# A change to a kernel

A Trainium2 kernel in raw Bass. Each change is traced through the code before it is run; then its result is given, and at the end why.

## The inputs

From the reference program:

~~~python
D_MODEL = 2048
BATCH = 1
SEQ = 256
DEPTH = 2
MIX = D_MODEL
D_MLA = MIX // 2
D_CONV = MIX - D_MLA
N_HEADS = 8
NOPE_DIM = 128
ROPE_DIM = 64
V_DIM = D_MLA // N_HEADS
QK_DIM = NOPE_DIM + ROPE_DIM
Q_LORA = 512
KV_LORA = 256
ROPE_THETA = 10000.0
Q_BLOCK = 128
CONV_K = 31
IN_COLS = Q_LORA + KV_LORA + ROPE_DIM + D_MLA + 2 * D_CONV + D_CONV
EPS = 1e-6
DEPTH_2 = 1
GRID_W = 64
D_MIX = D_MODEL
NH_A = 4
DH_A = D_MIX // 2 // NH_A
W_A = NH_A * DH_A
NH_B = 8
DH_B = (D_MIX - W_A) // NH_B
W_B = NH_B * DH_B
CHUNK = 64
WIN_ROWS_MAX = 8
WIN_COLS = 16
D_FF = ((8 * D_MODEL // 3 + 255) // 256) * 256
CONV_W = 3
N_MOD = 6
N_GATES = 4 * NH_A
IN_SIZES = (W_A, W_A, W_A, W_A, N_GATES, W_B, W_B, W_B)
IN_COLS_2 = sum(IN_SIZES)
IN_SPLITS = tuple(int(s) for s in np.cumsum(IN_SIZES)[:-1])
_drawn_inputs = setup_inputs
def setup_inputs(seed=0):
    out = dict(first_inputs(seed))
    for name, value in second_inputs(seed + 1).items():
        if name != "x":
            out[name + "_2"] = value
    return out
def setup_inputs(seed=0):
    import zlib
    import numpy as np
    out = dict(_drawn_inputs(seed))
    spreads = {}
    factors = {'ada_b': 2.794,
     'q_lat_g': 8.0,
     'kv_lat_g': 3.987,
     'q_norm_g': 8.0,
     'k_norm_g': 8.0,
     'glu_b': 8.0,
     'dw_b': 5.653,
     'conv_ln_g': 3.042,
     'conv_ln_b': 8.0,
     'b_pw': 5.612,
     'g_norm1_2': 8.0,
     'g_head_a_2': 45.2,
     'rpb_2': 8.0,
     'g_norm2_2': 8.0,
     'conv_b_2': 23.698,
     'g_final_2': 8.595}
    for name, (base, spread) in spreads.items():
        noise = np.random.default_rng([zlib.crc32(name.encode()), seed]).standard_normal(out[name].shape)
        drawn = base * np.exp(spread * noise) if base else spread * noise
        out[name] = __import__('jax').numpy.asarray(drawn.astype(out[name].dtype))
    for name, factor in factors.items():
        out[name] = (out[name] * factor).astype(out[name].dtype)
    return out
~~~

## The kernel

This version passes the check below. Parts that the changes do not touch are left out, as marked.

~~~python
from contextlib import ExitStack
import math
import concourse.bass as bass
from concourse import mybir
F32 = mybir.dt.float32
F32R = mybir.dt.float32r
I32 = mybir.dt.int32
ALU = mybir.AluOpType
ACT = mybir.ActivationFunctionType
AX_X = mybir.AxisListType.X
P = 128
T = 256
TT = T // P
DM = 2048
KT = DM // P
LAYERS = 2
NH = 8
NOPE, ROPE, QLORA, KVLORA = 128, 64, 512, 256
QK = NOPE + ROPE
HALF = ROPE // 2
DC = 1024
CT = DC // P
TAPS = 31
# ... lines 24 to 26 left out
GRID = 64
ROWS = T // GRID
# ... lines 29 to 31 left out
CB = 256
UK = 4
UNIT = UK * CB
RAW, PARTS = 8, 4
GROUP = 2048
AC = 1024
AU = KT * GROUP // AC
ASLOTS = 4
FSLOTS = 8
PAD = 2 * GRID - 1
HEADS_AHEAD = 4
MLSTM_FIRST = 3
MEAN_STEPS = (2, 8, 13)
LAST_MEAN_STEP = 1
VAR_STEP = 3
# ... lines 47 to 54 stand in the diff
ROPE_THETA = 10000.0
ROUND = 1.5 * 2.0 ** 23
PI_IN = 3.1415925
TWO_PI = (6.28125, 1.93500518798828125e-3, 3.01991598195675e-7)
class Product:
    def __init__(self, name, weights, blocks, cols, units, body, kind, hi, lo, col, ada=None, early=False):
        self.name, self.weights, self.blocks, self.cols = name, weights, blocks, cols
        self.native, self.unsplit = lo is None, 0
        self.units, self.body, self.kind, self.hi, self.lo = units, body, kind, hi, lo
        self.col, self.ada = col, ada
        self.early = early
        self.u0 = self.b0 = 0
    def unit(self, i, k, u):
        per = self.body * len(self.units)
        fixed = self.u0 + k * len(self.units) + u
        return i * per + fixed, fixed
def program(nc, a, out):
    ctx = ExitStack()
    base = -(-nc.sbuf_base // 32) * 32
    with ctx:
        def at(name, kb, shape, dt=F32):
            return nc.alloc_sbuf_tensor_at(name, shape, dt, offset=base + int(kb * 1024))
        def sem(name):
            return ctx.enter_context(nc.semaphore(name))
# ... lines 79 to 84 left out
        h_hi = at("h_hi", 80, [P, KT, T], F32R)
        h_lo = at("h_lo", 96, [P, KT, T], F32R)
# ... lines 87 to 95 left out
        par = at("par", 113, [P, 564])
        mod = at("mod", 115.25, [P, 12, KT])
# ... lines 98 to 101 left out
        c_act = at("c_act", 118 + 224 / 1024, [P, 2, KT])
# ... lines 103 to 110 left out
        ada_raw = at("ada_raw", W0, [P, ASLOTS, AC])
        ada_first = at("ada_first", 96, [P, FSLOTS - ASLOTS, AC])
        ada_acc = at("ada_acc", W0 + 16, [P, GROUP])
# ... lines 114 to 120 left out
        krope = at("krope", W0 + 31.5, [P, TT, ROPE])
# ... lines 122 to 131 left out
        UW = TAPS - 1 + T
        u_pad = at("u_pad", W1 + 16, [P, CT, UW])
# ... lines 134 to 147 left out
        sig = at("sig", W2 + 24, [P, 2, T])
# ... lines 149 to 155 left out
        kbT = at("kbT", B1 + 16, [P, NH, T])
        vb_tok = at("vb_tok", B1 + 24, [P, TT, DC])
        bias = at("bias", B1 + 32, [P, 2, NH, ROWS, GRID])
# ... lines 159 to 162 left out
        kaT = at("kaT", B1 + 24, [P, CT, T])
        va_tok = at("va_tok", B1 + 32, [P, TT, DC])
        ada_acc9 = at("ada_acc9", B1 + 48, [P, GROUP])
        oaT = at("oaT", B1 + 40, [P, CT, T])
# ... lines 167 to 196 left out
        g_free = [sem("g_free0"), sem("g_free1")]
        ada_loaded = [sem(f"ada_loaded{s}") for s in range(FSLOTS)]
        w_hi_done = sem("w_hi_done")
        w_split = sem("w_split")
# ... lines 201 to 206 stand in the diff
        ident_zero = sem("ident_zero")
        ident_done = sem("ident_done")
        ones_done = sem("ones_done")
        mask_done = sem("mask_done")
        silu_done = sem("silu_done")
        stat_ready = sem("stat_ready")
# ... lines 213 to 219 left out
        gap_summed = sem("gap_summed")
# ... lines 221 to 242 left out
        o_read = sem("o_read")
# ... lines 244 to 250 left out
        bias_masked = sem("bias_masked")
# ... lines 252 to 271 left out
        full = [(k, UK) for k in range(0, KT, UK)]
        prods = []
        def product(*args, **kw):
            g = Product(*args, **kw)
            if prods:
                g.u0 = prods[-1].u0 + prods[-1].blocks * len(prods[-1].units)
                g.b0 = prods[-1].b0 + prods[-1].blocks
                g.unsplit = prods[-1].unsplit + prods[-1].native * prods[-1].blocks * len(prods[-1].units)
            prods.append(g)
            return g
        def plain(start):
            return lambda i, k, B: start + (i * B + k) * CB
        O_ROPE, O_GATE = QLORA + KVLORA, QLORA + KVLORA + ROPE
        O_U, O_CG = O_GATE + DC, O_GATE + 3 * DC
        G = {}
        for l in range(LAYERS):
# ... lines 288 to 297 stand in the diff
            G["q", l] = product("q", a["w_q_up"][l], 4, 2 * QK, [(0, 2), (2, 2)], 4, "b",
                                lat[:, 0:4, :], None, lambda i, k, B: (i * B + k) * 2 * QK,
                                ada=(3 + 3 * l, 16, 1))
            G["pw", l] = product("pw", a["w_pw"][l], 4, CB, full[0:2], 4, "a", conv, None, plain(0),
                                 ada=(3 + 3 * l, 24, 1))
            G["outca", l] = product("outca", a["w_out"][l, DC:2 * DC], 4, CB, full[0:2], 4, "a", cgate, None, plain(0),
                                    ada=(4 + 3 * l, 0, 2))
            G["outcb", l] = product("outcb", a["w_out"][l, DC:2 * DC], 4, CB, full[0:2], 4, "a", cgate, None, plain(DM // 2),
                                    ada=(4 + 3 * l, 16, 2))
            G["outm", l] = product("outm", a["w_out"][l, 0:DC], 8, CB, full[0:2], 4, "a", m_hi, m_lo, plain(0))
        w2 = a["w_in_2"][0]
# ... lines 309 to 320 stand in the diff
        G["out2a"] = product("out2a", a["w_out_2"][0, 0:DC], 8, CB, full[0:2], 4, "a", hA_hi, hA_lo,
                             plain(0))
        G["upa"] = product("upa", a["w_up_2"][0], 2 * UP_FIRST, CB, full, 2, "a", h_hi, h_lo,
                           lambda i, k, B: i * CB + (1 - k) * DFF, ada=(11, 0, 0.5), early=True)
        G["upb"] = product("upb", a["w_up_2"][0], FT - 2 * UP_FIRST, CB, full, 2, "a", h_hi, h_lo,
                           lambda i, k, B: UP_FIRST * CB + i * CB + (1 - k) * DFF, early=True)
        G["down"] = product("down", a["w_down_2"][0], 8, CB,
                            [(k * FT // 12, (k + 1) * FT // 12 - k * FT // 12) for k in range(12)], 2, "a", G_hi, G_lo,
                            plain(0))
        after = {id(g): n for g, n in zip(prods, prods[1:] + [None])}
        PA, PB, PC = 236, 348, 476
# ... lines 332 to 338 left out
        for l in range(LAYERS):
            uses += ([f"norm{l}"] if l else []) + [f"mod{2 + 3 * l}", f"lat_q{l}", f"lat_kv{l}", f"mean{l}", f"var{l}",
# ... lines 341 to 344 left out
        USE = {n: i for i, n in enumerate(uses)}
        def stat_write(pe, use):
            if USE[use]:
                pe.wait_ge(stat_read, USE[use])
        def stat_wait(e, use):
            e.wait_ge(stat_ready, USE[use] + 1)
        X_TR, PAR_TR, KR_TR, QK_TR, Y_TR = 0, 8, [11, 28], [12, 29], 45
# ... lines 352 to 361 left out
        def acc_of(n):
            return {1: ada_acc1, 9: ada_acc9}.get(n, ada_acc)
# ... lines 364 to 397 left out
        def wait_loaded(e, g, i, k, u):
            per, fixed = g.body * len(g.units), g.unit(0, k, u)[1]
            e.wait_ge(w_loaded[fixed % RAW], i * (16 * per // RAW) + 16 * (fixed // RAW + 1))
        def wait_full(e, g, i, k):
            e.wait_ge(w_used, g.unit(i, k, len(g.units) - 1)[0] + 1)
        def wait_out(e, g):
            for p in range(2):
                e.wait_ge(g_free[p], 2 * ((g.b0 + g.blocks + 1 - p) // 2))
        def half(g, k, q):
            if g.kind == "s":
                return banks_g[(g.b0 + k) % 2][0][0:g.cols, 0:T]
            cols = T if g.kind == "a" else g.cols
            return banks_g[(g.b0 + k) % 2][q][:, 0:cols]
        def freed(ins, g, k):
            ins.then_inc(g_free[(g.b0 + k) % 2], 1)
        def wait_read(e, g, i, k, q):
            e.wait_ge(g_free[(g.b0 + k) % 2], i * g.body + (2 * ((g.b0 + k) // 2) + q + 1))
        def tile_of(t, i, k, q, B, first=0):
            return t[:, bass.ds(i * (2 * B) + (2 * k + q + first), 1), :].rearrange("p a b -> p (a b)")
# ... lines 417 to 424 left out
        def ada_pieces(before, u, units):
            if before is None or before[0].ada is None:
                return []
            g, i, k = before
            n, j0, each = g.ada
            per = int(g.body * len(g.units) * each)
            fixed = [j0 + f for v in units_beside(before, u, units) for f in range(math.ceil(v * each), math.ceil((v + 1) * each))]
            return [(n, i * per + f, i * (per // 2) + f // 2, f, i * (per // ASLOTS) + ((AU * (n - 2) + f) // ASLOTS + 2 * AU // FSLOTS + 1))
                    for f in fixed]
        block = ctx.enter_context(nc.Block())
        @block.sync
        def _(sp):
            def ada_load_first(n, j):
                w, grp, _ = groups[n]
                slot, c0 = (AU * n + j) % FSLOTS, grp * GROUP + j % 2 * AC
                src = w.rearrange("(p m) n -> p m n", m=KT)[:, j // 2:j // 2 + 1, c0:c0 + AC]
                sp.dma_start(first_slot(slot), src).then_inc(ada_loaded[slot], 16)
            def ada_load(n, m, fixed):
                w, grp, _ = groups[n]
                slot, c0 = fixed % ASLOTS, grp * GROUP + fixed % 2 * AC
                src = w.rearrange("(p m) n -> p m n", m=KT)[:, bass.ds(m, 1), c0:c0 + AC]
                sp.dma_start((ada_late if n == 11 else ada_raw)[:, slot:slot + 1, :], src).then_inc(ada_loaded[slot], 16)
            def load(g, i, k, before=None, _=None, __=None):
                if g is G["upa"] and before[0] is not g:
                    sp.wait_ge(hA_ready, NHA)
                for u, (k0, nk) in enumerate(g.units):
                    n, fixed = g.unit(i, k, u)
# ... lines 452 to 455 left out
                    dst = w_raw[:, fixed % RAW, 0:nk * g.cols].rearrange("p (k n) -> p k n", k=nk)
                    sp.dma_start(dst, src).then_inc(w_loaded[fixed % RAW], 16)
                    for m, j, row, f, _ in ada_pieces(before, u, len(g.units)):
                        if before[0] is G["upa"]:
                            wait_full(sp, G["out2a"], 1, G["out2a"].body - 1)
                        sp.wait_ge(ada_used, j + (AU * m - ASLOTS + 1))
                        ada_load(m, row, f)
            for n in range(2):
                for j in range(AU):
                    if n or j >= FSLOTS:
                        sp.wait_ge(ada_used, AU * n + j - FSLOTS + 1)
# ... lines 467 to 477 left out
        def _(pool):
# ... lines 479 to 487 left out
            pool.memset(eps_t[:], EPS)
            pool.memset(ones[:], 1.0).then_inc(ones_done, 1)
            link(pool.memset(causal[:], 0.0))
            for t in range(TT):
# ... lines 492 to 506 stand in the diff
                ins = pool.affine_select(out=lower[:, t, :], in_=lower[:, t, :], compare_op=ALU.is_ge,
                                         fill=FAR, base=-P * t, pattern=[[1, T]], channel_multiplier=-1)
            ins.then_inc(mask_done, 1)
            nrow = NH * (2 * WIN_ROWS - 1)
# ... lines 511 to 517 left out
            for r in range(ROWS):
                g0 = GRID * (r % 2)
                for h in range(NH):
                    src = bass.AP(rpb_pad.tensor, (h * (2 * WIN_ROWS - 1) + WIN_ROWS - 1 - r) * PAD,
                                  [[1, GRID], [PAD, ROWS], [1, GRID]])
                    pool.dma_start(bias[g0:g0 + GRID, r // 2, h], src).then_inc(bias_loaded, 16)
            pool.wait_ge(bias_loaded, 16 * ROWS * NH)
            every = bias[:].rearrange("p t h r c -> p (t h r) c")
            nv, near, outer = 2 * NH * ROWS, WIN_COLS // 2, GRID - WIN_COLS
            for g0 in range(0, P, GRID):
                left = every[g0:g0 + GRID, :, 0:outer]
                link(pool.affine_select(out=left, in_=left, compare_op=ALU.is_ge, fill=FAR,
                                        base=near - (GRID - 1), pattern=[[0, nv], [1, outer]],
                                        channel_multiplier=1))
                right = every[g0:g0 + GRID, :, WIN_COLS:GRID]
                ins = pool.affine_select(out=right, in_=right, compare_op=ALU.is_ge, fill=FAR,
# ... lines 534 to 539 stand in the diff
                                    pattern=[[-1, NHA], [0, P]], channel_multiplier=1))
# ... lines 541 to 548 stand in the diff
            def link(ins):
                steps[0] += 1
                ins.then_inc(act_step, 1)
                act.wait_ge(act_step, steps[0])
            act.dma_start(c_raw[:, 0, :], a["c"][0].rearrange("(p m) -> p m", m=KT)).then_inc(c_loaded, 16)
# ... lines 554 to 556 left out
            act.activation(c_act[:], c_raw[:], ACT.Silu).then_inc(silu_done, 1)
# ... lines 558 to 570 left out
            def tr_copy(n, dst):
                act.wait_ge(tr_ready, n + 1)
                sz = 1
                for d in dst.shape[1:]:
                    sz *= d
                src = ring3[n % 3][0:dst.shape[0], 0:sz]
# ... lines 577 to 582 stand in the diff
                    if done is not None and u == len(g.units) - 1 > 0:
                        done()
                    if not g.native:
                        if fixed >= PARTS:
                            act.wait_ge(w_used, n - PARTS + 1)
                        wait_loaded(act, g, i, k, u)
# ... lines 589 to 594 stand in the diff
                if done is not None and len(g.units) == 1:
                    done()
            def halves(g, dst, func, bias_of=None, view=lambda x: x, beside=None):
                def finish(i, k):
                    wait_full(act, g, i, k)
                    for q in range(2):
                        kw = {} if bias_of is None else {"bias": bias_of(i, k, q)}
                        freed(act.activation(dst(i, k, q), view(half(g, k, q)), func, **kw), g, k)
                ahead(act, g, prep, finish, beside)
            def narrow(g, dst):
                def finish(i, k):
                    wait_full(act, g, i, k)
                    for q in range(2):
                        cols = slice(q * P, (q + 1) * P)
                        freed(act.activation(dst[:, cols], half(g, k, 0)[:, cols], ACT.Copy), g, k)
                ahead(act, g, prep, finish)
            def norm_root(r, buf):
# ... lines 612 to 616 left out
                act.activation(rstd[:, 0, :], stat[:, 0:T], ACT.Sqrt, scale=1.0 / DM,
                               bias=eps_t[:]).then_inc(stat_read, 1)
            def norm(r, buf, shift):
                if r:
                    norm_root(r, buf)
                if shift is not None:
                    for t in range(KT):
                        act.wait_ge(t_ready, KT * r + t + 1)
                        act.activation(h_hi[:, t, :], buf[:, t, :], ACT.Identity,
                                       bias=mod[:, shift, t:t + 1]).then_inc(h_hi_ready, 1)
# ... lines 627 to 635 left out
            def attention(at_, lg, pt):
                def stage(_, s):
# ... lines 638 to 647 left out
                    if 0 <= h < NH:
                        n = NH * at_ + h
                        act.wait_ge(pt_ready, n + 1)
                        act.activation(pt[:, n % 2], bankT[:].rearrange("p (t q) -> p t q", t=TT),
                                       ACT.Copy).then_inc(pt_out, 1)
                return stage
            def split_hi(src, hi):
                act.activation(hi, src, ACT.Copy).then_inc(mix_hi_done, 1)
# ... lines 656 to 658 left out
            tr_copy(PAR_TR, par[:, 0:PB])
            tr_copy(PAR_TR + 1, par[:, PB:PB + 216])
# ... lines 661 to 665 left out
            for l in range(LAYERS):
                p0 = 118 * l
                norm(l, scr, 3 * l)
                g = G["lat", l]
                def full_copy(_, v, l=l):
                    if v < KT // 2:
                        for t in (2 * v, 2 * v + 1):
                            ins = act.activation(h_full[:, t, :], scr[:, t, :], ACT.Identity, bias=mod[:, 3 * l, t:t + 1])
                        if v == KT // 2 - 1:
                            ins.then_inc(h_full_ready, 1)
                halves(g, lambda i, k, q: lat[:, 2 * k + q, :], ACT.Copy, beside=full_copy)
                wait_out(act, G["lat", l])
# ... lines 678 to 691 stand in the diff
                    stat_wait(act, use)
                    ins = act.activation(rstd[:, s, :], stat[:, 0:T], ACT.Sqrt, scale=1.0 / n, bias=eps_t[:])
                    ins.then_inc(stat_read, 1)
                ahead(act, G["ub", l], prep, lambda i, k: gate_of_u(i, k, G["ub", l]))
                halves(G["gate", l], lambda i, k, q: gate[:, 2 * k + q, :], ACT.Silu)
                halves(G["cgate", l], lambda i, k, q: cgate[:, 2 * k + q, :], ACT.Silu)
                g = G["kv", l]
                def kv_out(i, k, g=g):
                    wait_full(act, g, i, k)
                    for q in range(2):
                        src = half(g, k, q)
                        act.activation(k_tok[:, q, k, 0:NOPE], src[:, 0:NOPE], ACT.Copy)
                        freed(act.activation(v_tok[:, q, k * P:(k + 1) * P], src[:, NOPE:2 * NOPE], ACT.Copy), g, k)
                ahead(act, g, prep, kv_out)
                link(act.activation(k_tok[:, :, :, NOPE:QK], krope[:].unsqueeze(2).to_broadcast([P, TT, NH, ROPE]), ACT.Copy))
                act.activation(k_sq[:], k_tok[:].rearrange("p t h d -> p (t h) d"), ACT.Square).then_inc(qk_squared, 1)
                act.wait_ge(stat_read, USE[f"mean{l}"] + 1)
                act.activation(ln_sq[:], conv[:], ACT.Square).then_inc(ln_squared, 1)
                def qk_root(s, l=l):
                    act.wait_ge(qk_ss, 2 * l + s + 1)
                    act.activation(ss[:, s, :], ss[:, s, :], ACT.Sqrt, scale=1.0 / QK,
                                   bias=eps_t[:]).then_inc(qk_std, 1)
                def channel_norm(_, n, l=l, p0=p0):
                    if n == VAR_STEP + 1:
                        stat_wait(act, f"var{l}")
                        act.activation(rstd[:, 0, :], stat[:, 0:T], ACT.Sqrt, scale=1.0 / DC,
                                       bias=eps_t[:]).then_inc(stat_read, 1)
                    if n == VAR_STEP + 3:
                        for c in range(CT):
                            if c % 4 == 0:
                                act.wait_ge(ln_scaled, 2 * l + c // 4 + 1)
                            act.activation(conv[:, c, :], conv[:, c, :], ACT.Silu, scale=par[:, p0 + 94 + c:p0 + 95 + c],
                                           bias=par[:, p0 + 102 + c:p0 + 103 + c]).then_inc(un_ready, 1)
# ... lines 725 to 731 left out
                for b in range(16):
                    dst = (qnT, knT, qrT, krT)[b // 4]
                    tr_copy(QK_TR[l] + b, dst[0:(P, ROPE)[b // 8], 2 * (b % 4):2 * (b % 4) + 2, :])
                attend = attention(l, logit, probT)
                def attend_and_split(_, s, l=l, attend=attend):
                    attend(0, s)
                    if s >= STAGES:
                        act.wait_ge(o_read, NH * (l + 1))
                        j = 4 * (s - STAGES)
                        if j < CT:
                            split_hi(gate[:, j:j + 4, :], m_hi[:, j:j + 4, :])
                ahead(act, G["outca", l], prep, none, attend_and_split)
                ahead(act, G["outcb", l], prep, none, lambda _, s: attend_and_split(_, s + HALF_STEPS))
                squares(G["outm", l], l + 1)
# ... lines 746 to 759 stand in the diff
                    act.wait_ge(rows_ready, 1)
                    act.wait_ge(gate_bias_loaded, 16)
                    for d in range(2):
                        act.activation(i_row[:, d, :], bankT[0:NHA, d * T:(d + 1) * T], ACT.Identity,
                                       bias=g_bias[:, 2 * d:2 * d + 1])
                        ins = act.activation(f_row[:, d, :], bankS[0:NHA, d * T:(d + 1) * T], ACT.Identity,
                                             bias=g_bias[:, 2 * d + 1:2 * d + 2])
                    link(ins)
                    link(act.activation(l_row[:], f_row[:], ACT.Abs))
                    link(act.activation(l_row[:], l_row[:], ACT.Exp, scale=-1.0))
                    act.activation(l_row[:], l_row[:], ACT.Ln, bias=1.0).then_inc(soft_ready, 1)
                elif s == MLSTM_FIRST:
                    stat_wait(act, "cols")
                    act.activation(a_col[:].rearrange("p d t h -> p (d t h)"), stat[:, 0:4 * NHA], ACT.Copy).then_inc(stat_read, 1)
                    act.wait_ge(stat_read, USE["cols"] + 1)
                h, d = divmod(s - MLSTM_FIRST, 3)
                if 0 <= h < NHA and d < 2:
# ... lines 777 to 780 left out
                    act.activation(floor_[:, d, :], bankT[:, T:2 * T], ACT.Exp, scale=-1.0).then_inc(decay_done, 1)
# ... lines 782 to 790 left out
            def head_root(h):
                stat_wait(act, f"hA{h}")
                act.activation(hstd[:, h % 2, :], stat[:, 0:T], ACT.Sqrt, scale=1.0 / DHA,
                               bias=eps_t[:]).then_inc(stat_read, 1)
# ... lines 795 to 803 left out
            def glu_act(i, k, g, i0):
                for q in range(2):
                    if k == 0:
                        wait_read(act, g, i, 0, q)
                        act.activation(glu[:, q, :], glu[:, q, :], ACT.Gelu,
                                       bias=par[:, bass.ds(i * 2 + 2 * i0 + PB + 40 + q, 1)]).then_inc(glu_out, 1)
                    else:
                        wait_read(act, g, i, 1, q)
                        act.activation(tile_of(G_hi, i, 0, q, 1, 2 * i0), glu[:, q, :], ACT.Copy).then_inc(G_hi_done, 1)
# ... lines 813 to 819 left out
        def _(dve):
# ... lines 821 to 825 left out
            def ada_zero(n):
                dve.memset(acc_of(n)[:], 0.0).then_inc(ada_zeroed, 1)
                dve.wait_ge(ada_zeroed, n + 1)
            def ada_add(n, j, m, fixed, rounds):
                slot, acc = fixed % ASLOTS, acc_of(n)[:, fixed % 2 * AC:(fixed % 2 + 1) * AC]
                dve.wait_ge(ada_loaded[slot], rounds * 16)
                if n or j >= 2:
                    dve.wait_ge(ada_used, j + (AU * n - 1))
                dve.scalar_tensor_tensor(out=acc, in0=(ada_late if n == 11 else ada_raw)[:, slot, :],
                                         scalar=c_act[:, 0 if n < 6 else 1, bass.ds(m, 1)],
                                         in1=acc, op0=ALU.mult, op1=ALU.add).then_inc(ada_used, 1)
            def mod_out(n):
                stat_wait(dve, f"mod{n}")
                b = groups[n][2]
                ins = dve.tensor_tensor(mod[:, n, :], stat[:, 0:KT], par[:, b:b + KT], ALU.add)
                ins.then_inc(stat_read, 1)
                dve.wait_ge(stat_read, USE[f"mod{n}"] + 1)
            def ada_start(n):
                for j in range(AU):
                    slot, c = (AU * n + j) % FSLOTS, slice(j % 2 * AC, (j % 2 + 1) * AC)
                    acc = acc_of(n)[:, c]
                    dve.wait_ge(ada_loaded[slot], 16 * ((AU * n + j) // FSLOTS + 1))
                    if n or j >= 2:
                        dve.wait_ge(ada_used, j + (AU * n - 1))
                    dve.scalar_tensor_tensor(out=acc, in0=first_slot(slot)[:, 0, :], scalar=c_act[:, 0, j // 2:j // 2 + 1],
                                             in1=acc, op0=ALU.mult, op1=ALU.add).then_inc(ada_used, 1)
            def prep(g, i, k, before=None, beside=None, done=None):
                for u, (k0, nk) in enumerate(g.units):
                    n, fixed = g.unit(i, k, u)
                    if done is not None and u == len(g.units) - 1 > 0:
                        done()
                    if not g.native:
                        dve.wait_ge(w_hi_done, n + 1 - g.unsplit)
                        sz = nk * g.cols
# ... lines 860 to 877 stand in the diff
                link(dve.reciprocal(rstd[:, 0, :], rstd[:, 0, :]))
            def norm(r, buf, gain, scale, shift):
                if r:
                    norm_root(r)
                if r in GAP_MOD:
                    dve.wait_ge(gap_summed, r)
                    b = groups[GAP_MOD[r]][2]
                    link(dve.tensor_tensor(mod[:, GAP_MOD[r], :], bankO[:, 0:KT], par[:, b:b + KT], ALU.add))
                if scale is not None:
                    link(dve.scalar_tensor_tensor(out=gainA[:], in0=mod[:, scale, :], scalar=1.0,
                                                  in1=par[:, gain:gain + KT], op0=ALU.add, op1=ALU.mult))
                    per_tile = gainA[:]
                else:
                    per_tile = par[:, gain:gain + KT]
                for t in range(KT + 2):
# ... lines 893 to 895 left out
                    if t >= 2 and shift is not None:
# ... lines 897 to 901 left out
            def attention(at_, lg, scale, mask_of, finish):
                def stage(_, s):
# ... lines 904 to 922 left out
                    if 0 <= h < NH:
                        dve.wait_ge(o_ready, NH * at_ + h + 1)
                        finish(h, bankO[:, 0:T]).then_inc(o_read, 1)
# ... lines 926 to 931 left out
            def residual(g, n, first=0, r=None):
                if r is not None:
                    dve.memset(sq_of[r][:, 1:3], 0.0).then_inc(sq_summed, 1)
                def finish(i, k):
                    if r is not None:
# ... lines 937 to 939 left out
                        dve.tensor_tensor(total, total, sq_of[r][:, (k + 1) % 2], ALU.add).then_inc(sq_summed, 1)
                    wait_full(dve, g, i, k)
                    for q in range(2):
                        x = tile_of(xT, i, k, q, g.body, first)
                        ins = dve.scalar_tensor_tensor(out=x, in0=half(g, k, q), scalar=col_of(mod[:, n, :], i, k, q, g.body, first),
# ... lines 945 to 956 left out
            link(dve.tensor_scalar(turns, ang, 0.5 / math.pi, ROUND, ALU.mult, ALU.add))
            link(dve.tensor_scalar(turns, turns, ROUND, None, ALU.subtract))
            for part in TWO_PI:
                link(dve.scalar_tensor_tensor(out=ang, in0=turns, scalar=-part, in1=ang, op0=ALU.mult, op1=ALU.add))
            link(dve.tensor_scalar(ang, ang, PI_IN, -PI_IN, ALU.min, ALU.max))
            link(dve.tensor_scalar(cosT[:], ang, 0.5 * math.pi, None, ALU.add))
            link(dve.tensor_scalar(turns, cosT[:], PI_IN, -2.0 * math.pi, ALU.is_gt, ALU.mult))
            link(dve.tensor_tensor(turns, turns, cosT[:], ALU.add))
            dve.tensor_scalar(turns, turns, PI_IN, -PI_IN, ALU.min, ALU.max).then_inc(rope_reduced, 1)
            dve.wait_ge(tr_read, PAR_TR + 3)
            norm_root(0)
# ... lines 968 to 974 stand in the diff
                p0 = 118 * l
                norm(l, scr, p0 + 48, 3 * l + 1, 3 * l)
                through(G["lat", l])
                through(G["krope", l])
# ... lines 979 to 992 stand in the diff
                mod_out(3 * l + 2)
                dve.wait_ge(stat_read, USE[f"lat_kv{l}"] + 1)
                link(dve.reciprocal(rstd[:], rstd[:]))
                for j in range(6):
                    ins = dve.scalar_tensor_tensor(out=lat[:, j, :], in0=lat[:, j, :], scalar=par[:, p0 + 64 + j:p0 + 65 + j],
                                                   in1=rstd[:, 0 if j < 4 else 1, :], op0=ALU.mult, op1=ALU.mult)
                ins.then_inc(lat_ready, 1)
                through(G["ub", l], lambda i, k: value_of_u(i, k, G["ub", l]))
                def convolve(steps, l=l, p0=p0):
                    for n in steps:
                        pair, k = divmod(n, TAPS)
                        for c in range(2):
                            ch = 2 * pair + c
                            acc, src = conv[:, ch, :], u_pad[:, ch, k:k + T]
                            w = dwT[:, l, ch, k:k + 1]
                            if k == 0:
                                ins = dve.tensor_scalar(acc, src, w, par[:, p0 + 86 + ch:p0 + 87 + ch], ALU.mult, ALU.add)
                            else:
                                dve.wait_ge(conv_tap, CT * TAPS * l + 2 * (n - 1) + c + 1)
                                ins = dve.scalar_tensor_tensor(out=acc, in0=src, scalar=w, in1=acc,
                                                               op0=ALU.mult, op1=ALU.add)
                            ins.then_inc(conv_tap, 1)
                wait_out(dve, G["ub", l])
# ... lines 1016 to 1021 left out
                dve.wait_ge(conv_tap, CT * TAPS * (l + 1))
                mean = stat[:, 0:T].unsqueeze(1).to_broadcast([P, CT, T])
                dve.scalar_tensor_tensor(out=conv[:], in0=mean, scalar=-1.0 / DC, in1=conv[:], op0=ALU.mult,
                                         op1=ALU.add).then_inc(stat_read, 1)
# ... lines 1026 to 1028 left out
                def qk_scale(s, x, gain, l=l):
                    dve.wait_ge(qk_std, 2 * l + s + 1)
                    link(dve.reciprocal(ss[:, s, :], ss[:, s, :]))
                    for t in range(TT):
                        for h in range(NH):
                            ins = dve.scalar_tensor_tensor(out=x[:, t, h, :], in0=x[:, t, h, :],
# ... lines 1035 to 1037 left out
                def qk_rotate(s, x, l=l):
# ... lines 1039 to 1044 left out
                    for j, (u, v) in enumerate(((x1, cos), (x2, sin), (x2, cos), (x1, sin))):
                        ins = dve.tensor_tensor(ropet[:, j], u, v, ALU.mult)
                    link(ins)
                    dve.tensor_tensor(x1, ropet[:, 0], ropet[:, 1], ALU.subtract)
                    dve.tensor_tensor(x2, ropet[:, 2], ropet[:, 3], ALU.add).then_inc(qk_ready, 1)
                def channel_norm(_, n, l=l):
                    if n == VAR_STEP + 2:
                        dve.wait_ge(stat_read, USE[f"var{l}"] + 1)
# ... lines 1053 to 1091 left out
            wait_out(dve, G["vb"])
            dve.wait_ge(bias_masked, 2)
# ... lines 1094 to 1124 left out
            def head_decay(n):
                dve.wait_ge(row_bcast, n + 1)
                dve.tensor_tensor(decay[:, n % 2], bankT[:, 0:T].unsqueeze(1).to_broadcast([P, TT, T]),
                                  (lower, causal)[n % 2][:], ALU.add).then_inc(decay_in, 1)
# ... lines 1129 to 1133 left out
            def head_output(n):
# ... lines 1135 to 1139 left out
                dve.wait_ge(stat_read, USE[f"den{h}_{d}"] + 1)
# ... lines 1141 to 1143 left out
                dst = hA[:, 2 * h:2 * h + 2, :] if d == 0 else htmp[:]
                dve.tensor_tensor(dst, pairT(bankO[:]), inv, ALU.mult).then_inc(num_read, 1)
                dve.wait_ge(num_read, n + 1)
                if d:
                    dve.tensor_tensor(hA[:, 2 * h:2 * h + 2, :], hA[:, 2 * h:2 * h + 2, :], htmp[:], ALU.add).then_inc(hA_done, 1)
# ... lines 1149 to 1169 left out
            def head_norm(h):
                dve.wait_ge(stat_read, USE[f"hA{h}"] + 1)
                link(dve.reciprocal(hstd[:, h % 2, :], hstd[:, h % 2, :]))
                for c in (2 * h, 2 * h + 1):
                    ins = dve.scalar_tensor_tensor(out=hA[:, c, :], in0=hA[:, c, :], scalar=par[:, PB + c:PB + c + 1],
# ... lines 1175 to 1188 left out
            def glu_dve(i, k, g, i0):
                wait_full(dve, g, i, k)
                for q in range(2):
                    if k == 0:
                        src, acc = half(g, k, q), glu[:, q, :]
                        w = [par[:, bass.ds(i * 2 + 2 * i0 + first + q, 1)] for first in (PB + 84, PC, PC + FT)]
                        dve.tensor_scalar(acc, src, w[1], None, ALU.mult).then_inc(glu_tap, 1)
                        dve.wait_ge(glu_tap, i * 4 + (4 * i0 + 2 * q + 1))
                        dve.scalar_tensor_tensor(out=acc[:, 1:T], in0=src[:, 0:T - 1], scalar=w[0], in1=acc[:, 1:T],
                                                 op0=ALU.mult, op1=ALU.add).then_inc(glu_tap, 1)
                        dve.wait_ge(glu_tap, i * 4 + (4 * i0 + 2 * q + 2))
                        ins = dve.scalar_tensor_tensor(out=acc[:, 0:T - 1], in0=src[:, 1:T], scalar=w[2],
                                                       in1=acc[:, 0:T - 1], op0=ALU.mult, op1=ALU.add)
                        freed(ins, g, k)
                    else:
                        dve.wait_ge(glu_out, i * 2 + (2 * i0 + q + 1))
                        ins = dve.tensor_tensor(glu[:, q, :], glu[:, q, :], half(g, k, q), ALU.mult)
                        freed(ins, g, k)
                if k == 1:
                    for q in range(2):
                        dve.wait_ge(G_hi_done, i * 2 + (2 * i0 + q + 1))
                        dve.tensor_tensor(tile_of(G_lo, i, 0, q, 1, 2 * i0), glu[:, q, :],
                                          tile_of(G_hi, i, 0, q, 1, 2 * i0).bitcast(F32), ALU.subtract).then_inc(G_ready, 1)
# ... lines 1212 to 1218 left out
        def _(pe):
            def multiply(g, beside=None, ready=None, by_tile=False):
                def step(i, k):
# ... lines 1222 to 1224 left out
                    for u, (k0, nk) in enumerate(g.units):
                        n, fixed = g.unit(i, k, u)
# ... lines 1227 to 1257 left out
            def summed(use, tiles, cols=T):
# ... lines 1259 to 1261 left out
                last.then_inc(stat_ready, 1)
            def reduce_mod(n):
                pe.wait_ge(ada_used, AU * (n + 1))
                stat_write(pe, f"mod{n}")
                acc = acc_of(n)
                for t in range(KT):
                    last = pe.matmul(stat[:, t:t + P], acc[:, t * P:(t + 1) * P], ones[:], start=True, stop=True)
                last.then_inc(stat_ready, 1)
            def norm_first(buf):
# ... lines 1271 to 1274 left out
                last.then_inc(stat_ready, 1)
            def norm(r):
# ... lines 1277 to 1284 left out
                if r in GAP_MOD:
                    pe.wait_ge(ada_used, AU * (GAP_MOD[r] + 1))
# ... lines 1287 to 1290 left out
                last.then_inc(stat_ready, 1)
                if r in GAP_MOD:
                    mod_tiles(range(GAP_FIRST, KT)).then_inc(gap_summed, 1)
# ... lines 1294 to 1297 left out
            def attention(at_, scores, v_of, lg, pt, skip=False):
                def stage(_, s):
# ... lines 1300 to 1304 left out
                    if 0 <= h < NH:
                        n = NH * at_ + h
                        pe.wait_ge(pt_out, n + 1)
                        if h:
                            pe.wait_ge(o_read, n)
# ... lines 1310 to 1329 left out
            for b in range(8):
                dst = tr_bank(X_TR + b)
# ... lines 1332 to 1338 left out
            for b, ss_ in enumerate(((0, 1, 2), (3, 4))):
                dst = tr_bank(PAR_TR + b)
# ... lines 1341 to 1346 left out
            dst = tr_bank(PAR_TR + 2)
# ... lines 1348 to 1355 left out
            for l in range(LAYERS):
# ... lines 1357 to 1361 left out
                wait_out(pe, G["krope", l])
                dst = tr_bank(KR_TR[l])
# ... lines 1364 to 1373 left out
                def mean(pair, l=l):
                    if pair == 0:
                        stat_write(pe, f"mean{l}")
                    pe.wait_ge(conv_tap, CT * TAPS * l + 2 * TAPS * (pair + 1))
                    for c in (2 * pair, 2 * pair + 1):
                        last = pe.matmul(stat[:, 0:T], ones[:], conv[:, c, :], start=(c == 0), stop=(c == CT - 1))
                    if pair == CT // 2 - 1:
                        last.then_inc(stat_ready, 1)
# ... lines 1382 to 1394 left out
                for b in range(16):
                    dst = tr_bank(QK_TR[l] + b)
# ... lines 1397 to 1421 left out
            wait_out(pe, G["vb"])
# ... lines 1423 to 1441 left out
            def mlstm(_, s):
# ... lines 1443 to 1449 left out
                elif s == MLSTM_FIRST:
# ... lines 1451 to 1458 left out
                    last.then_inc(stat_ready, 1)
# ... lines 1460 to 1491 left out
            pe.wait_ge(o_read, NH * 3)
# ... lines 1493 to 1502 left out
            for b in range(8):
                dst = tr_bank(Y_TR + b)
# ... lines 1505 to 1527 left out
~~~

## The check

Each version is built for the chip and then run in the instruction-level simulator with its race detector on. The run must end, and the outputs must be finite and agree with the reference within bounds. A version can fail by a data race, a semaphore race, a deadlock, NaN or inf, wrong values, a read of memory that it has not written, or a refusal by the build. The simulator fills memory that was never written with NaN and refuses most reads of bytes that still belong to an earlier tile. The race detector takes semaphore waits and drains, with what follows from them, as order. Queue order serves between TensorE's matmuls and transposes, except in the row-tile case below; on another engine it does not order a compute instruction's write after an earlier compute instruction's read, whatever the distance. It also counts as data races, when nothing orders them, two engines on one PSUM bank and 32-partition quadrant, reads included; two matmuls from different row tiles of one tiling mode into one bank and quadrant; and two Pool instructions in which different Q7 cores both read or both write the same 16 partitions, the cores being counted from each operand's start partition. A wait on an engine's compute instruction covers its earlier compute instructions. Most reads of SBUF or PSUM bytes last written under another tensor's name are refused, padding included.

## Change 1, to the kernel above

~~~diff
--- before.py
+++ after.py
@@ -47,8 +47,7 @@
 STAGES = NH + 5
 GAP_MOD = {1: 4, 2: 7, 3: 10}
 GAP_FIRST = 6
-ZEROED_EARLY = (2,)
-ZEROED_POOL = (5, 11)
+DVE_GROUPS = (0, 1, 11)
 MOD_STEP = 1
 UP_FIRST = 8
 HALF_STEPS = 8
@@ -201,6 +200,8 @@
         w_used = sem("w_used")
         ada_used = sem("ada_used")
         ada_zeroed = sem("ada_zeroed")
+        ada_scaled = sem("ada_scaled")
+        pool_zeroed = sem("pool_zeroed")
         const_loaded = sem("const_loaded")
         x_loaded = sem("x_loaded")
         c_loaded = sem("c_loaded")
@@ -288,10 +289,10 @@
             wi = a["w_in"][l]
             G["lat", l] = product("lat", wi, 3, CB, full, 3, "a", h_hi, h_lo, plain(0), ada=(2 + 3 * l, 0, 1))
             G["krope", l] = product("krope", wi, 1, ROPE, full, 1, "s", h_hi, h_lo, plain(O_ROPE), ada=(2 + 3 * l, 12, 1))
-            G["ua", l] = product("ua", wi, 4, CB, full, 2, "a", h_hi, h_lo,
-                                 lambda i, k, B: O_U + i * CB + (1 - k) * DC, ada=(2 + 3 * l, 16, 1))
-            G["ub", l] = product("ub", wi, 4, CB, full, 2, "a", h_hi, h_lo,
-                                 lambda i, k, B: O_U + 2 * CB + i * CB + (1 - k) * DC, ada=(3 + 3 * l, 0, 1))
+            G["ua", l] = product("ua", wi, 4, CB, full, 4, "a", h_hi, h_lo,
+                                 lambda i, k, B: O_U + k // 2 * CB + (1 - k % 2) * DC, ada=(2 + 3 * l, 16, 1))
+            G["ub", l] = product("ub", wi, 4, CB, full, 4, "a", h_hi, h_lo,
+                                 lambda i, k, B: O_U + (2 + k // 2) * CB + (1 - k % 2) * DC, ada=(3 + 3 * l, 0, 1))
             G["gate", l] = product("gate", wi, 4, CB, full, 4, "a", h_hi, h_lo, plain(O_GATE))
             G["cgate", l] = product("cgate", wi, 4, CB, full, 4, "a", h_full, None, plain(O_CG))
             G["kv", l] = product("kv", a["w_kv_up"][l], 8, CB, [(0, 2)], 8, "b", lat[:, 4:6, :], None, plain(0))
@@ -309,12 +310,12 @@
         O_KA, O_VA, O_OA, O_G = DC, 2 * DC, 3 * DC, 4 * DC
         O_QB = O_G + 4 * NHA
         G["qb"] = product("qb", w2, 4, CB, full, 2, "a", h_hi, h_lo, plain(O_QB))
-        G["kb"] = product("kb", w2, 4, CB, full, 2, "a", h_hi, h_lo, plain(O_QB + DC), ada=(8, 0, 1))
-        G["vb"] = product("vb", w2, 4, CB, full, 2, "b", h_hi, h_lo, plain(O_QB + 2 * DC), ada=(8, 16, 1))
+        G["kb"] = product("kb", w2, 4, CB, full, 4, "a", h_hi, h_lo, plain(O_QB + DC), ada=(8, 0, 1))
+        G["vb"] = product("vb", w2, 4, CB, full, 4, "b", h_hi, h_lo, plain(O_QB + 2 * DC), ada=(8, 16, 1))
         G["qa"] = product("qa", w2, 4, CB, full, 4, "a", h_hi, h_lo, plain(0))
-        G["ka"] = product("ka", w2, 4, CB, full, 2, "a", h_hi, h_lo, plain(O_KA), ada=(9, 0, 1))
-        G["va"] = product("va", w2, 4, CB, full, 2, "b", h_hi, h_lo, plain(O_VA), ada=(9, 16, 1))
-        G["oa"] = product("oa", w2, 4, CB, full, 2, "a", h_hi, h_lo, plain(O_OA), ada=(10, 0, 1))
+        G["ka"] = product("ka", w2, 4, CB, full, 4, "a", h_hi, h_lo, plain(O_KA), ada=(9, 0, 1))
+        G["va"] = product("va", w2, 4, CB, full, 4, "b", h_hi, h_lo, plain(O_VA), ada=(9, 16, 1))
+        G["oa"] = product("oa", w2, 4, CB, full, 4, "a", h_hi, h_lo, plain(O_OA), ada=(10, 0, 1))
         G["mg"] = product("mg", w2, 1, 4 * NHA, full, 1, "s", h_hi, h_lo, plain(O_G))
         G["out2b"] = product("out2b", a["w_out_2"][0, DC:2 * DC], 8, CB, full[0:2], 8, "a", qbT, None, plain(0),
                              ada=(10, 16, 1))
@@ -492,15 +493,34 @@
                 ins = pool.affine_select(out=causal[:, t, :], in_=causal[:, t, :], compare_op=ALU.is_ge,
                                          fill=FAR, base=P * t, pattern=[[-1, T]], channel_multiplier=1)
             ins.then_inc(mask_done, 1)
+            def ada_zero(n, free):
+                pool.wait_ge(*free)
+                pool.memset(acc_of(n)[:], 0.0).then_inc(pool_zeroed, 1)
+                pool.wait_ge(pool_zeroed, n - 1)
+            def ada_sum(n, j0=0, j1=AU):
+                for j in range(j0, j1):
+                    pool.wait_ge(ada_scaled, AU * (n - 2) + j + 1)
+                    if j >= 2:
+                        pool.wait_ge(ada_used, AU * n + j - 1)
+                    acc = acc_of(n)[:, j % 2 * AC:(j % 2 + 1) * AC]
+                    pool.tensor_tensor(acc, acc, ada_raw[:, j % ASLOTS, :], ALU.add).then_inc(ada_used, 1)
+                pool.wait_ge(ada_used, AU * n + j1)
+            def summed_by(n):
+                return stat_ready, USE[f"mod{n}"] + 1
             pool.wait_ge(mask_done, 1)
+            ada_zero(2, summed_by(0))
             for l in range(LAYERS):
+                ada_sum(3 * l + 2)
+                ada_zero(3 * l + 3, summed_by(3 * l + 2))
+                ada_sum(3 * l + 3)
                 wait_out(pool, G["pw", l])
                 link(pool.memset(qrT[ROPE:P], 0.0))
                 pool.memset(krT[ROPE:P], 0.0).then_inc(rope_padded, 1)
                 pool.wait_ge(rope_padded, l + 1)
+                ada_zero(3 * l + 4, summed_by(3 * l + 3))
+                ada_sum(3 * l + 4)
                 if l + 1 < LAYERS:
-                    pool.wait_ge(gap_summed, l + 1)
-                    pool.memset(ada_acc[:], 0.0).then_inc(ada_zeroed, 1)
+                    ada_zero(3 * l + 5, (gap_summed, l + 1))
             wait_out(pool, G["outm", LAYERS - 1])
             link(pool.memset(lower[:], 0.0))
             for t in range(TT):
@@ -534,6 +554,12 @@
                                         base=(GRID - 1) + near - 1 - WIN_COLS,
                                         pattern=[[0, nv], [-1, outer]], channel_multiplier=-1)
                 ins.then_inc(bias_masked, 1)
+            ada_zero(8, (gap_summed, 2))
+            ada_sum(8)
+            ada_zero(9, (o_read, NH * 3))
+            ada_sum(9)
+            ada_zero(10, summed_by(8))
+            ada_sum(10, 0, AU // 2)
             wait_out(pool, G["mg"])
             link(pool.memset(sel[:], 0.0))
             link(pool.affine_select(out=sel[:], in_=sel[:], compare_op=ALU.not_equal, fill=1.0, base=0,
@@ -541,8 +567,8 @@
             pool.dma_start(g_bias[:], a["b_gates_2"][0].rearrange("(k r) -> r k", r=NHA),
                            allow_slow_non_contiguous=True).then_inc(gate_bias_loaded, 16)
             pool.memset(one_row[:], 1.0).then_inc(sel_done, 1)
-            pool.wait_ge(gap_summed, 3)
-            pool.memset(ada_acc[:], 0.0).then_inc(ada_zeroed, 1)
+            ada_sum(10, AU // 2)
+            ada_zero(11, (gap_summed, 3))
         @block.scalar
         def _(act):
             steps = [0]
@@ -577,6 +603,11 @@
                 if len(dst.shape) == 3:
                     src = src.rearrange("p (a b) -> p a b", b=dst.shape[2])
                 act.activation(dst, src, ACT.Copy).then_inc(tr_read, 1)
+            def ada_scale(n, j, m, fixed, rounds):
+                slot = fixed % ASLOTS
+                act.wait_ge(ada_loaded[slot], rounds * 16)
+                act.activation(ada_raw[:, slot, :], ada_raw[:, slot, :], ACT.Copy,
+                               scale=c_act[:, 0 if n < 6 else 1, m:m + 1]).then_inc(ada_scaled, 1)
             def prep(g, i, k, before=None, beside=None, done=None):
                 for u, (k0, nk) in enumerate(g.units):
                     n, fixed = g.unit(i, k, u)
@@ -589,6 +620,9 @@
                         sz = nk * g.cols
                         act.activation(w_hi[:, fixed % PARTS, 0:sz], w_raw[:, fixed % RAW, 0:sz],
                                        ACT.Copy).then_inc(w_hi_done, 1)
+                    for piece in ada_pieces(before, u, len(g.units)):
+                        if piece[0] not in DVE_GROUPS:
+                            ada_scale(*piece)
                     if beside is not None:
                         for v in units_beside(before, u, len(g.units)):
                             beside(before[1], v)
@@ -678,14 +712,16 @@
                 act.activation(lat_sq[:], lat[:], ACT.Square).then_inc(lat_squared, 1)
                 narrow(G["krope", l], kropeT)
                 def gate_of_u(i, k, g, l=l, p0=p0):
-                    if k == 1:
+                    if k % 2:
                         return
                     wait_full(act, g, i, k)
-                    wait_read(act, g, i - 1, 1, 1)
+                    if k:
+                        wait_read(act, g, i, k - 1, 1)
+                    else:
+                        wait_out(act, G["krope", l] if g is G["ua", l] else G["ua", l])
                     for q in range(2):
-                        ins = act.activation(sig[:, q, :], half(g, k, q), ACT.Sigmoid,
-                                             bias=par[:, bass.ds(i * 2 + p0 + 78 + q + (4 if g is G["ub", l] else 0), 1)])
-                        freed(ins, g, k)
+                        c = p0 + 78 + q + k + (4 if g is G["ub", l] else 0)
+                        freed(act.activation(sig[:, q, :], half(g, k, q), ACT.Sigmoid, bias=par[:, c:c + 1]), g, k)
                 ahead(act, G["ua", l], prep, lambda i, k: gate_of_u(i, k, G["ua", l]))
                 tr_copy(KR_TR[l], krope[:])
                 for s, (use, n) in enumerate(((f"lat_q{l}", QLORA), (f"lat_kv{l}", KVLORA))):
@@ -746,14 +782,14 @@
             norm(2, scr2, 6)
             flip = lambda x: x.rearrange("p (r c) -> p r c", c=GRID)
             halves(G["qb"], lambda i, k, q: flip(tile_of(qbT, i, k, q, 2))[:, :, ::-1], ACT.Copy, view=flip)
-            halves(G["kb"], lambda i, k, q: tile_of(kbT, i, k, q, 2), ACT.Copy)
-            halves(G["vb"], lambda i, k, q: vb_tok[:, q, bass.ds(i * (2 * CB) + k * CB, CB)], ACT.Copy)
+            halves(G["kb"], lambda i, k, q: kbT[:, 2 * k + q, :], ACT.Copy)
+            halves(G["vb"], lambda i, k, q: vb_tok[:, q, k * CB:(k + 1) * CB], ACT.Copy)
             attend = attention(2, logit2, probT2)
             halves(G["qa"], lambda i, k, q: tile_of(qaT, i, k, q, 4), ACT.Copy, beside=attend)
             act.wait_ge(o_read, NH * 3)
-            halves(G["ka"], lambda i, k, q: tile_of(kaT, i, k, q, 2), ACT.Copy)
-            halves(G["va"], lambda i, k, q: va_tok[:, q, bass.ds(i * (2 * CB) + k * CB, CB)], ACT.Copy)
-            halves(G["oa"], lambda i, k, q: tile_of(oaT, i, k, q, 2), ACT.Sigmoid)
+            halves(G["ka"], lambda i, k, q: kaT[:, 2 * k + q, :], ACT.Copy)
+            halves(G["va"], lambda i, k, q: va_tok[:, q, k * CB:(k + 1) * CB], ACT.Copy)
+            halves(G["oa"], lambda i, k, q: oaT[:, 2 * k + q, :], ACT.Sigmoid)
             narrow(G["mg"], g_T)
             def mlstm(_, s):
                 if s == 0:
@@ -860,18 +896,16 @@
                         dve.tensor_tensor(w_lo[:, fixed % PARTS, 0:sz], w_raw[:, fixed % RAW, 0:sz],
                                           w_hi[:, fixed % PARTS, 0:sz].bitcast(F32), ALU.subtract).then_inc(w_split, 1)
                     for piece in ada_pieces(before, u, len(g.units)):
-                        ada_add(*piece)
+                        if piece[0] in DVE_GROUPS:
+                            ada_add(*piece)
                     if beside is not None:
                         for v in units_beside(before, u, len(g.units)):
                             beside(before[1], v)
                 if done is not None and len(g.units) == 1:
                     done()
             def through(g, finish=none, beside=None):
-                if g.ada is not None and g.ada[1] == 0:
-                    if g.ada[0] in ZEROED_POOL:
-                        dve.wait_ge(ada_zeroed, g.ada[0] + 1)
-                    elif g.ada[0] not in ZEROED_EARLY:
-                        ada_zero(g.ada[0])
+                if g.ada is not None and g.ada[0] in DVE_GROUPS:
+                    dve.wait_ge(pool_zeroed, g.ada[0] - 1)
                 ahead(dve, g, prep, finish, beside)
             def norm_root(r):
                 dve.wait_ge(stat_read, USE[f"norm{r}"] + 1)
@@ -968,7 +1002,6 @@
             ada_zero(1)
             ada_start(1)
             mod_out(0)
-            ada_zero(2)
             mod_out(1)
             prep(prods[0], 0, 0)
             for l in range(LAYERS):
@@ -979,14 +1012,14 @@
                 dve.memset(u_pad[:, :, 0:TAPS - 1], 0.0).then_inc(u_done, 1)
                 def value_of_u(i, k, g, l=l, p0=p0):
                     first = 4 if g is G["ub", l] else 0
-                    if k == 0:
+                    if k % 2 == 0:
                         return
                     wait_full(dve, g, i, k)
-                    wait_read(dve, g, i, 0, 1)
+                    wait_read(dve, g, i, k - 1, 1)
                     for q in range(2):
-                        dst = u_pad[:, bass.ds(i * 2 + q + first, 1), TAPS - 1:UW].rearrange("p a b -> p (a b)")
-                        ins = dve.scalar_tensor_tensor(out=dst, in0=half(g, k, q),
-                                                       scalar=par[:, bass.ds(i * 2 + p0 + 70 + q + first, 1)],
+                        c = k - 1 + q + first
+                        ins = dve.scalar_tensor_tensor(out=u_pad[:, c, TAPS - 1:UW], in0=half(g, k, q),
+                                                       scalar=par[:, p0 + 70 + c:p0 + 71 + c],
                                                        in1=sig[:, q, :], op0=ALU.add, op1=ALU.mult)
                         freed(ins, g, k)
                 through(G["ua", l], lambda i, k: value_of_u(i, k, G["ua", l]))
~~~

### Trace

1. Hunks in order.
- Constants: `ZEROED_EARLY`, `ZEROED_POOL` go; `DVE_GROUPS = (0, 1, 11)` comes.
- New semaphores `ada_scaled`, `pool_zeroed`.
- `ua`, `ub`, `kb`, `vb`, `ka`, `va`, `oa`: body 2 becomes 4; new column lambdas for `ua`, `ub`.
- Pool: `ada_zero` memsets `acc_of(n)`; `ada_sum` adds `ada_raw` slots into it and increments `ada_used`, groups 2 to 10; zero of 11.
- ScalarE: `ada_scale` multiplies `ada_raw` in place by `c_act`; `gate_of_u` and the `halves` destinations get static indices.
- VectorE: `ada_add` only for group 11; `through` waits `pool_zeroed`; `ada_zero(2)` removed; `value_of_u` static.

2. Counts. AU = 16·2048/1024 = 32. `pool_zeroed` increments run in order 2, 3, ..., 11, so zero n brings it to n−1, equal to `pool.wait_ge(pool_zeroed, n - 1)`. VectorE waits for 10 at `upa`, the last increment. `ada_scaled`: ScalarE scales pieces in product order, group n piece j being number 32(n−2)+j+1. Group 2: `lat` 3·4 = 12 pieces, `krope` 4 (12..15), `ua` 16 (16..31). Group 3: `ub` 0..15, `q` 4·2 = 8 (16..23), `pw` 24..31. Group 4: 16 + 16. Groups 8, 9: 16 + 16. Group 10: `oa` 16, `out2b` 16. All reach 32.

3. Is `m:m + 1` static? `m` is i·(per//2)+f//2. Every product with a group in 2..10 now has blocks equal to body (3/3, 1/1, 4/4, 8/8), so i is only 0 for them. `ahead` is left out. `wait_loaded` for `ua`: per = 16, 16·16//8 = 32, times i = 0, no effect.

4. Column mapping. `ua` k = 0..3 gives O_U+DC, O_U, O_U+CB+DC, O_U+CB, the old order (i,k) = (0,0),(0,1),(1,0),(1,1). Gate bias: k = 2 gives p0+78+q+2, old i·2 = 2. Value: k = 3 gives c = 2+q, again equal. `kbT[:, 2*k+q]` equals `tile_of` with i·4+2k+q unrolled. Indices agree.

5. `sig` reuse. Block k = 2 overwrites `sig` after `wait_read(act, g, i, 1, 1)`, which waits for both VectorE frees of block 1. For k = 0 of `ub`, `wait_out(act, G["ua", l])` covers the last VectorE read in `ua`. For `ua` it waits for `krope`, whose frees come from ScalarE's own earlier `narrow`. `value_of_u` waits `wait_read(dve, g, i, k - 1, 1)`, both sigmoids. Closed.

6. Slot chain of `ada_raw`. Load waits `ada_used ≥ j + 32m − 3`: piece j−4 has been added by Pool, which waited `ada_scaled` for it. Scale waits `ada_loaded`. Add waits `ada_scaled`. For group 2, j = 0 the load waits 61; the count of rounds, 2·32//8+1 = 9, is unchanged. `c_act` was written by ScalarE's Silu; ordering to the scale runs through VectorE's first-group reads, `ada_used`, the load and `ada_loaded`.

7. Hand-over on `ada_used`. VectorE gives 1..64, Pool 65..352, VectorE 353..384. Pool's first add: zero 2 waits `stat_ready` for `mod0`, which only implies 32. The add of piece j = 0 follows a load waiting 61, so VectorE increments 62..64 are not ordered by that chain alone. Does another chain order them? The scale of piece 0 sits in ScalarE's `prep` one block behind `lat` block 0, after `norm(0, ...)`, which waits `t_ready` from VectorE's norm, placed after `ada_start(1)` and `mod_out(1)`. That wait covers all 64 increments. At group 11: `dve.wait_ge(pool_zeroed, 10)` follows Pool's `wait_ge(ada_used, 352)`; the first `ada_add` waits 351. Ordered.

8. Pool against Pool. Adds j and j+2 share a half: `wait_ge(ada_used, AU*n + j - 1)` means adds up to j−2 are done. Adds j and j+1 are unordered, but they touch different halves and different slots. All operands start at partition 0 with 128 partitions, so each core keeps its own 16 partitions in every instruction. The memset precedes the adds through `pool_zeroed`; the next memset follows the closing wait AU·n+j1 and TensorE's read. The Trainium skill, page "GPSIMD Engine Reference", lists `tensor_tensor` on SBUF as legal; no PSUM operand appears.

9. Zero conditions. Zero 2 after `mod0` read, 3 after `mod2`, 4 after `mod3`, 5 after `gap_summed` 1 (group 4), 8 after `gap_summed` 2 (group 7), 10 after `mod8`, 11 after `gap_summed` 3. `ada_acc9` at B1+48: zero waits `o_read ≥ 24`; the removed VectorE zero in `through(G["ka"])` stood after attention 2 likewise. Other tenants of B1+48 and of W0+16 are left out.

10. Deadlock, first layer. Pool now blocks on ada work before `rope_padded`. Zero 3 needs TensorE's `reduce_mod(2)`; it waits `ada_used ≥ 96`. The last pieces of group 2 are scaled in ScalarE's `prep` of the block after `ua` block 3, that is `ub` block 0, issued in `ahead` for `ua`. VectorE did its adds at the same position before, so TensorE's placement fits. Loads of group 3 pieces 0..3 need ≤ 96; piece 4 needs add 0 of group 3, hence `mod2`. The sync queue stalls at piece 4, which lies beside `ub` block 2, after the weight load of its unit 0. VectorE's `mod_out(3l+2)` stands between `through(ua)` and `through(ub)`, so TensorE reduces `mod2` without `ub` finishing. ScalarE's `stat_wait` for `lat_q`, `lat_kv` also precedes `ub`. No cycle.

11. `ada_sum(3)` ends with pieces beside the last `pw` block, scaled while preparing `outca` block 0; then `wait_out(pw)`, `rope_padded`, zero 4. `mod3` follows `var` in `uses`; its TensorE position is left out. The old VectorE `ada_zero(4)` at the start of `through(outca)` overwrote the same buffer, so `mod3` was reduced before `outca`. The transposes before `outca` may need `rope_padded`; that needs the sync queue to have loaded piece 31 of group 3, which needs Pool adds, ScalarE scales and TensorE's `pw` matmuls issued earlier. It resolves.

12. Second part. `bias_masked` precedes `ada_sum(8)`; loads of group 8 pieces from 4 on stall until Pool finishes masks, whose waits (`outm` out, own DMAs) do not depend on `kb`. Zero 9 needs attention 2, run beside `qa`, which carries no ada; group 8 finishes in `prep` of `qa` block 0. `ada_sum(10, 0, 16)` ends with pieces scaled while preparing `mg`, before `wait_out(pool, G["mg"])`; `sel_done` follows, then pieces 16..31. Piece 16 waits `ada_used ≥ 335`, met by 336.

13. Values. Scale then add in fp32 matches the former multiply-add closely. `ada_zeroed` now has only VectorE's 0 and 1.

14. Weighing. No printed line shows a certain fault. The riskiest new access is Pool's first increment of `ada_used` beside VectorE's, closed by `act.wait_ge(t_ready, ...)` ahead of the scale; next is the overwrite of `sig`, closed by `wait_out(act, G["ua", l])`. Remaining risk lies in left-out buffer overlaps and in the builder accepting a pointer scale with `ACT.Copy`, on which the Trainium skill does not say. The forecast is a pass.

Verdict before the run: it passes the check (chance of passing: 66 in 100).

### Result

The version failed with a data race.

~~~text
RaceCondition: Serialization hazard (Pool instruction with Q7 core 0 writing SBUF partitions 64-79 then Pool instruction with Q7 core 4 writing SBUF partitions 64-79): the earlier instruction is Pool instruction #256 and engine Pool is only synchronized with Pool instructions through #255 when the current instruction issues; two Q7 cores both reading, or both writing, the same 16 SBUF partitions at the same time can corrupt data and hang the Pool engine (seen on trn2 hardware). Make the Pool engine wait for the earlier instruction's completion before it issues the current one.
Earlier instruction:
I-2916 :  PL TensorScalarAffineSelect out=[dt.float32@bias_119_set+262160:[[4096, 64], [64, 64], [1, 48]]] in=[R[Pool_val_-246811958_2917], dt.float32@bias_119_set+262160:[[4096, 64], [64, 64], [1, 48]]] base=54 pattern=[[0, 64], [-1, 48]] channel_multiplier=-1 compare_op=AluOpType.is_ge fill_value=nan  update:S[bias_masked]++1
Current instruction:
I-2920 :  PL Memset wait:S[gap_summed]>=2 out=[dt.float32@ada_acc_80_set:[[2048, 128], [1, 2048]]] mode=Const constant=0  update:S[pool_zeroed]++1
~~~

## Trying a fix

The message sets the Pool's affine_select on `bias` (#256, increment of `bias_masked`) against the memset of `ada_acc` in `ada_zero(8, (gap_summed, 2))`. The select covers the right columns of `every[g0:g0 + GRID]` at `g0 = 64`: core 0, counted from partition 64, writes partitions 64-79. The memset starts at partition 0, so its core 4 writes 64-79. Pool is synchronized only through #255, the linked left-hand select; `gap_summed` is no wait on #256. The change put `ada_zero(8, ...)` directly behind this loop; step 8 of the trace counted only operands that start at partition 0. The repair must supply Pool's wait on #256: `bias_masked` rises once for each of two `g0`, so 2, ahead of the memset. The memset of `krT[ROPE:P]` already has its wait on `rope_padded`.

~~~diff
--- before.py
+++ after.py
@@ -555,4 +555,5 @@
                                         pattern=[[0, nv], [-1, outer]], channel_multiplier=-1)
                 ins.then_inc(bias_masked, 1)
+            pool.wait_ge(bias_masked, 2)
             ada_zero(8, (gap_summed, 2))
             ada_sum(8)
~~~

The wait for 2 needs both right-hand selects complete before the memset issues, so core 0 and core 4 no longer share partitions 64-79. VectorE already waits for the same count, and both increments come from Pool instructions ahead of the wait, so it adds no deadlock. The remaining risk is a fault hidden so far in groups 8 to 11, such as another user of `ada_acc9` or the hand-over at `upa`. A pass is the more likely result. Chance of passing: 77 in 100.

The patched version passed the check.

The run confirms that the wait for `bias_masked` at 2 removes the reported race and that the later fault named as a risk did not appear; the patched version was not run on a chip. The patch cures the fault with real completion order. It gives up only the overlap of the last mask select with the memset for group 8, and keeps the whole change. The printed lines show no other place to mend.

## Why change 1 failed

The deciding rule comes from the check: cores are counted from each operand's start partition, and two cores may not write the same 16 partitions unordered, even in different tensors.

Before the change `wait_out(pool, G["mg"])` came next. The frees of `mg` follow `act.wait_ge(o_read, NH * 3)`, whose last eight increments follow VectorE's `dve.wait_ge(bias_masked, 2)`.

The message says that such a pair can corrupt data and hang the Pool engine, as seen on trn2 hardware; this kernel was not run on a chip.

The trace in hindsight. Step 8 went wrong: "All operands start at partition 0 with 128 partitions, so each core keeps its own 16 partitions in every instruction." That holds among the new adds and memsets only. The existing Pool instructions next to them were not examined, although the check's description states how cores are counted.

Step 12 visited the place, "`bias_masked` precedes `ada_sum(8)`", but tested only for deadlock. The missing Pool wait stands out beside `pool.wait_ge(rope_padded, l + 1)` before `ada_zero(3 * l + 4, ...)`.

Step 14's "No printed line shows a certain fault" was therefore false. The counts of `pool_zeroed` and `ada_scaled` in step 2 hold. Step 11 asserted that `mod3` follows `var` although that part of `uses` is left out. The trace named no fault, and the patched version showed none besides this one.

To carry over. When a change inserts an instruction into the Pool queue, compare the start partition of each of its operands with those of every Pool instruction before or after it that no wait yet separates from it, whatever tensors they touch. Where the starts differ and different cores would both read, or both write, the same 16 partitions, find the wait, direct or through another engine, that covers the earlier instruction's completion.
